# A change to a kernel

A Trainium2 kernel in raw Bass. Each change is traced through the code before it is run; then its result is given, and at the end why.

## The inputs

From the reference program:

~~~python
D_MODEL = 1024
BATCH = 1
SEQ = 256
DEPTH = 2
GRID_W = 64
CTX_LEN = 256
HEAD_DIM = 64
N_SLOTS = D_MODEL // HEAD_DIM
CONV_CH = D_MODEL // 2
CONV_W = 3
NA_HEADS = N_SLOTS // 2
NA_ROWS = 8
NA_COLS = 16
SWA_HEADS = N_SLOTS // 2
SWA_KV_HEADS = max(1, SWA_HEADS // 4)
SWA_WINDOW = 128
BLOCK = 128
DIFF_HEADS = N_SLOTS // 4
D_FF = 256 * math.ceil(8 * D_MODEL / 3 / 256)
N_EXPERTS = 8
TOP_K = 2
D_FF_EXPERT = D_FF // 2
ROPE_THETA = 10000.0
EPS = 1e-6
NEG = -1e30
N_EVEN = (DEPTH + 1) // 2
N_ODD = DEPTH // 2
NA_W = NA_HEADS * HEAD_DIM
EV_Q = 3 * CONV_CH + NA_W
EV_KV = 2 * NA_W
EV_OUT = CONV_CH + NA_W
C_Q = SWA_HEADS * HEAD_DIM
C_KV = SWA_KV_HEADS * HEAD_DIM
D_QK = DIFF_HEADS * 2 * HEAD_DIM
D_V = DIFF_HEADS * 2 * HEAD_DIM
OD_Q = C_Q + D_QK
OD_KV = 2 * C_KV + D_QK + D_V
OD_OUT = C_Q + D_V
DEPTH_2 = 1
A_HEAD_DIM = 64
A_HEADS_PER_GROUP = 4
A_GROUPS = ((128, 1), (512, 4), (2048, 16))
A_HEADS = A_HEADS_PER_GROUP * len(A_GROUPS)
B_HEADS = 8
B_NOPE = 64
def setup_inputs(seed=0):
    out = dict(first_inputs(seed))
    for name, value in second_inputs(seed + 1).items():
        if name != "x":
            out[name + "_2"] = value
    return out
def setup_inputs(seed=0):
    import zlib
    import numpy as np
    out = dict(_drawn_inputs(seed))
    spreads = {}
    factors = {'ev_q_g': 8.0,
     'ev_k_g': 8.0,
     'ev_rpb': 8.0,
     'od_cq_g': 8.0,
     'od_ck_g': 8.0,
     'od_sink': 8.0,
     'od_dq_g': 8.0,
     'od_dk_g': 5.448,
     'od_lam_q1': 3.032,
     'od_lam_k2': 5.406,
     'b_gate_2': 8.0,
     'mla_q_norm_2': 3.251,
     'od_subln_g': 3.112}
    for name, (base, spread) in spreads.items():
        noise = np.random.default_rng([zlib.crc32(name.encode()), seed]).standard_normal(out[name].shape)
        drawn = base * np.exp(spread * noise) if base else spread * noise
        out[name] = jnp.asarray(drawn.astype(out[name].dtype))
    for name, factor in factors.items():
        out[name] = (out[name] * factor).astype(out[name].dtype)
    return out
~~~

## The kernel

This version passes the check below. Parts that the changes do not touch are left out, as marked.

~~~python
import itertools
import math
from collections import Counter
from contextlib import ExitStack
import numpy as np
import concourse.bass as bass
from concourse import mybir
F32 = mybir.dt.float32
R32 = mybir.dt.float32r
U32 = mybir.dt.uint32
I32 = mybir.dt.int32
ALU = mybir.AluOpType
ACT = mybir.ActivationFunctionType
AX = mybir.AxisListType
D = 1024
# ... lines 16 to 94 left out
    def then_inc(self, sem, n):
        return self
# ... lines 97 to 126 left out
class Book:
    def __init__(self):
        self.at, self.now, self.sems, self.counting, self.by = {}, Counter(), {}, True, {}
    def did(self, name, *key, by=1):
        sem = SEM_OF.get(name, name)
        self.now[sem] += by
        if self.counting:
            assert (name, *key) not in self.at, (name, key)
            assert self.by.setdefault(sem, self.engine) == self.engine, (name, sem)
            self.at[name, *key] = sem, self.now[sem]
        assert self.at[name, *key] == (sem, self.now[sem]), (name, key)
        return self.sems.get(sem), by
# ... lines 139 to 141 left out
class Due:
    def __init__(self, book, past=()):
        self.book, self.past = book, dict(past)
    def __call__(self, *events):
        if self.book.counting:
            return []
        out = {}
        for event in events:
            sem, at = self.book.at[event]
            if self.past.get(sem, 0) < at:
                self.past[sem] = out[sem] = at
        return [(self.book.sems[sem], at) for sem, at in out.items()]
    def inner(self):
        return Due(self.book, self.past)
class Weight:
    def __init__(self, name, shape, at=None, turned=False):
        self.name, self.at, self.turned = name, [(0, n) for n in shape] if at is None else at, turned
    def __getitem__(self, idx):
        idx = idx if isinstance(idx, tuple) else (idx,)
        spans, out = list(self.at), []
        for span in spans:
# ... lines 163 to 169 left out
            else:
                lo, hi, _ = want.indices(b - a)
# ... lines 172 to 182 left out
class Packed:
    def __init__(self):
        self.start, self.size, self.blocks = {}, Counter(), {}
    def place(self, w):
# ... lines 187 to 206 left out
def _build(nc, ctx, I, cst_d, scr_d, out_d, packed):
    W = {name: Weight(name, SHAPES[name]) for name in WEIGHTS}
    book = Book()
    did = book.did
# ... lines 211 to 237 left out
    WORK = SLOT0 + 3 * 4096
    slot_raw, slot_lo, slot_hi, slot_sum = [], [], [], []
    def slot(col):
# ... lines 241 to 249 left out
    CB = cols("silu_rows", CB0, 2048)
# ... lines 251 to 267 left out
    slot_e = [slot(WORK + n) for n in (0, 4096, 14336, 18432, 22528)]
# ... lines 269 to 363 left out
    place, bank_of, emptied = {}, {}, {}
# ... lines 365 to 399 left out
    NORM = {
        "a": dict(after="x", free=[],
                  xs=[V[:, 0:1024], V[:, 1024:2048]] + XSa, tm=TMa, out=AT4a, tiles=4, mod=[
            groups("n1a", sc1, sh1, 0), groups("n1a", sc1, sh1, 1)]),
        "f": dict(after=("o", 0), free=[("prod", "o", 0, 1, 3), ("res", ("o", 0), 1, 3)],
                  xs=XSf * 2, tm=TMf, out=AT4f, tiles=4, mod=[
            groups("n2a", sc2, sh2, 0), groups("n2a", sc2, sh2, 1)]),
        "o": dict(after=("ff2", 1), free=[("prod", "ff2", 1, 1, 3), ("res", ("ff2", 1), 1, 3)],
                  xs=XSo * 2, tm=TMo, out=AT4o, tiles=4, mod=[
            groups("n1b", sc1b, sh1b, 0), groups("n1b", sc1b, sh1b, 1)]),
        "s": dict(after="moe", free=[("moe_h", 0), ("moe_h", 1)],
                  xs=XSs, tm=TMs, out=AT2s, tiles=2, mod=[((lambda k: col("norm_mix_pre_2", k)), None, [("vt",)])]),
        "t": dict(after="mix", free=[("post", "mix", t, h) for t in range(2) for h in range(2)],
# ... lines 413 to 441 left out
        return [(name, i // 24, i // 3 % 8, i % 3)] if i >= 0 else []
    def next_tiles(at, *events):
# ... lines 444 to 450 stand in the diff
    def again(e, at, body):
        for s, n in at["due"](("flag",)):
            e.wait_ge(s, n)
        taken = e.value_load(FLG[0:1, 0:1], min_val=0, max_val=1)
        outer, before = at["due"], Counter(book.now)
        with e.If(taken == 1):
            at.update(due=outer.inner(), gate="again")
            body(1)
            at.update(due=outer, gate="")
        with e.Else():
            for name, n in list(book.now.items()):
                if n > before[name]:
                    if before[name]:
                        e.wait_ge(book.sems.get(name), before[name])
                    e.sem_inc(book.sems.get(name), n - before[name])
# ... lines 466 to 478 left out
            self.n, self.pre, self.sink, self.diff, self.skew = n, pre, sink, diff, skew
            self.total = sum(k[1] for k in qk[0][1])
# ... lines 481 to 487 stand in the diff
                    self.slot_of[i, x] = c % len(p)
                    self.held[i, x] = c - len(p)
                    c += 1
            self.order = [(i, x) for i, u in enumerate(units) for x in range(len(u.qk))]
# ... lines 492 to 495 left out
        def P(self, i, x):
            return self.p[self.slot_of[i, x]][:, 0:self.units[i].total]
        def PT(self, i):
            return self.pt[i % len(self.pt)][:, 0:self.units[i].total]
    HEADS = {}
    def prob(st, i):
        return ("pmix", st, i) if HEADS[st].units[i].diff else ("exp", st, i, 0)
    def turned(st, i):
        return ("ptc_a" if i % 2 else "ptc_v", st, i)
    def p_free(st, i, x):
        c = HEADS[st].held[i, x]
        if c < 0:
            return []
        j, y = HEADS[st].order[c]
        return [("pmix", st, j) if y else ("turn", st, j)]
    def l0_units():
        out = []
        for t in range(4):
            for h in range(8):
# ... lines 515 to 528 left out
                pre += [("v_a" if j % 2 else "v_v", "l0", j) for j in range(4)]
# ... lines 530 to 532 left out
    HEADS["a0"] = Heads(l0_units(), 3, Pa, PTa,
# ... lines 534 to 563 left out
    HEADS["a1"] = Heads(l1_units(), 2, [XN[0], XN[1], XR[0], XR[1], XR[3], TC, TS], XT,
# ... lines 565 to 579 left out
    HEADS["a2"] = Heads(dil_units(), 3, Ps, PTs, {(t, 1): (YA[t], 2, OAT, t * 128) for t in range(2)})
# ... lines 581 to 591 left out
    HEADS["a3"] = Heads(mla_units(), 3, Ps, PTs, {t: (YBs[t], 4, OBT, t * 128) for t in range(2)})
    over = {
        "a0": dict(fresh=[("clo", 3)], masks=[], out_free=[("clo", 3)]),
        "a1": dict(fresh=[("ht", "dk", 3), ("olo", "dk", 3), ("orot", "dk", 3)], masks=[("l1",)],
                   out_free=[("prod", "od", "dk", 3)]),
        "a2": dict(fresh=[("gate", 3, 1), *normed_lo("s", 0)], masks=[("msk2",)], out_free=[("gate", 3, 1)]),
        "a3": dict(fresh=[("pv", "a2", 23), ("latl", 1, 1)], masks=[], out_free=[("gate", 3, 1)]),
# ... lines 599 to 604 stand in the diff
        return [("fhi", st, group), ("flo", st, group)]
    CH = ((0, 512), (512, 512), (1024, 384))
    CONV = ((512, "c"), (1024, "u"), (0, "g"))
    ODD = ((0, 512, "cq"), (512, 512, "dq"), (1792, 512, "dv"), (1024, 256, "ckv"), (1280, 512, "dk"))
    def tensor_program(e):
        due = Due(book)
        state = dict(tile=0, due=due, gate="", sums=iter(()))
        open_slots, turn_of = [0, 1, 2] + slot_e, Counter()
        last_in, after_slot, holder = {}, {}, {}
        def done(name, *key):
            if book.counting:
                place[name, *key] = state["tile"]
            return did(name, *key)
        def use(src, k, n, gate=""):
            i = state["tile"]
            state["tile"] += 1
            if book.counting:
                s = min(open_slots, key=lambda s: last_in.get(s, s - 100))
                packed.place(src)
                TILES.append(Tile(src, k, n, s, last_in.get(s), gate))
                last_in[s] = i
            t = TILES[i]
            for s, n_ in state["due"](("hi", i), ("lo", i)):
                e.wait_ge(s, n_)
            return t, t.hi(), t.lo()
        def sums(p, jj):
            l, part = MODS[p][:2]
            o = part * D + jj * 256
            i = state["tile"]
            state["tile"] += 1
            if book.counting:
                src = W["ada_w"][l, :, o:o + 256].t()
                packed.place(src)
                s = min(open_slots, key=lambda s: last_in.get(s, s - 100))
                TILES.append(Tile(src, 2, 1024, s, last_in.get(s), ""))
                TILES[i].sums, TILES[i].done = (p, jj), ("msum", p, jj)
# ... lines 641 to 647 stand in the diff
        def consumed(t, *event):
            t.done = event
            for p, jj in itertools.islice(state["sums"], 1):
                sums(p, jj)
        RINGS = {"8": range(8), "6": range(6), "5": range(5), "4": range(4), "7": (0, 1, 2, 3, 4, 6, 7), "o": (6, 7),
                 "m": (5,), "y": (4, 5, 6, 7)}
        def take(ring, *key):
            r = RINGS[ring]
            b = r[turn_of[ring] % len(r)]
            turn_of[ring] += 1
            if book.counting:
                bank_of[key] = b
            for s, n in state["due"](*emptied.get(holder.get(b), ())):
                e.wait_ge(s, n)
            holder[b] = key
            return PS[b]
# ... lines 664 to 671 left out
        def proj(key, x, nt, K, src, n, ready, ring="8", stop=True):
            bs = [take(ring, *key, t) for t in range(nt)]
            kc = 2048 // n
            for k0 in range(0, K, kc):
                m = min(kc, K - k0)
                tile, hi, lo = use(src[k0 * 128:(k0 + m) * 128, :], m, n)
                for t in range(nt):
                    for k in range(k0, k0 + m):
                        for s, n_ in state["due"](*ready(t, k)):
# ... lines 681 to 689 left out
                    consumed(tile, "prod", *key, nt - 1)
            return bs
        def feat(key, x, src, f0, m, ntok, ready, ring):
            tile, hi, lo = use(src[:, f0 * 128:(f0 + m) * 128], KT, m * 128)
            per = 512 // ntok
            for j in range(m):
                if j % per == 0:
                    b = take(ring, *key, j // per)
                o = (j % per) * ntok
                for k in range(KT):
                    for s, n in state["due"](*ready):
# ... lines 701 to 705 left out
            consumed(tile, "prod", *key, (m - 1) // per)
        def mod_product(p, hf, kh, ring="m"):
            l, part = MODS[p][:2]
            at = part * D + hf * 512
            if kh == 0:
                take(ring, "mod", p, hf)
            b = bank("mod", p, hf)
            tile, hi, lo = use(W["ada_w"][l, kh * 512:kh * 512 + 512, at:at + 512], 4, 512)
            for s, n in state["due"](("stq_hi",), ("stq_lo",)):
                e.wait_ge(s, n)
            for k in range(4):
                for i, w in enumerate((hi, lo)):
# ... lines 718 to 721 left out
        def mod_spread(p, hf, ring):
            g = GROW[(2 * p + hf) % 2][0:5, :]
            for s, n in state["due"](("grow", p, hf), (f"bias{(2 * p + hf) % 2}", p, hf), ("cst",)):
                e.wait_ge(s, n)
            sel = cst[0:5, SEL:SEL + 256].rearrange("p (v c) -> p v c", v=2)[:, :, 0]
            b = take(ring, "spread", p, hf)
# ... lines 728 to 730 left out
        def norm_turn(N, p):
            w = NORM[N]
            for k0 in range(0, KT, 2):
                b = take("6", "nt", N, p, k0)
                for k in (k0, k0 + 1):
                    for t in range(2):
                        for s, n in state["due"](xn(N, 2 * p + t)):
                            e.wait_ge(s, n)
                        o = (k - k0) * 256 + t * 128
                        m = tr(b[:, o:o + 128], w["xs"][2 * p + t][:, k * 128:(k + 1) * 128])
                m.then_inc(*done("nt", N, p, k0))
# ... lines 742 to 747 stand in the diff
                        e.wait_ge(s, n)
                    for x, (q, keys) in enumerate(u.qk):
                        b = take("5", "score", st, i, x)
                        at = 0
                        for kap, kn, mask in keys:
                            by_pe = mask is not None and u.skew
# ... lines 754 to 762 left out
                if A.has(j):
                    b = take("5", "turn", st, j)
                    for s, n in state["due"](prob(st, j)):
# ... lines 766 to 771 left out
                if A.has(j):
                    u = A.units[j]
                    if u.first:
                        take("o", "o", st, u.group)
                    for s, n in state["due"](turned(st, j)):
# ... lines 777 to 783 left out
                if A.has(j) and A.units[j].last:
                    g = A.units[j].group
                    y, nc_ = A.fin[g][:2]
                    b = take("5", "fin", st, g)
                    for s, n in state["due"](("fy", st, g)):
                        e.wait_ge(s, n)
# ... lines 790 to 795 stand in the diff
                e.wait_ge(s, n_)
            for c in range(n):
# ... lines 798 to 800 left out
        for g, (p, hf) in enumerate(first):
# ... lines 802 to 806 left out
        if book.counting:
            del open_slots[3:]
        for p in range(2):
            norm_turn("a", p)
# ... lines 811 to 817 stand in the diff
            head_turn(("q", t), XQ[t], 4, [("hn", "q", t)])
        proj(("l0", "k"), x4(AT4a), 4, KT, w_ev[:, 2048:2560], 512, rdy("a"))
        for jj in range(2):
            for c0, nm in CONV:
                feat(("conv", nm, jj), AT4a, w_ev[:, c0:c0 + 512], 2 * jj, 2, 512, normed("a", 0) + normed("a", 1), "8")
# ... lines 823 to 829 stand in the diff
        r0 = lambda t, k: [("chi", k), ("clo", k)] if k < 4 else fin_done("a0", t)
        for half in range(2):
            proj(("o", 0, half), y0, 4, KT, W["ev_w_out"][0][:, half * 512:half * 512 + 512], 512, r0, "6")
        for p in range(2):
            norm_turn("f", p)
# ... lines 835 to 841 stand in the diff
            for f0 in range(0, 11, 2):
                m = min(2, 11 - f0)
                feat(("ff1", blk, f0), AT4f, W["ffn_w1"][0][:, bs], f0, m, 512, nf, "7")
                feat(("ff3", blk, f0), AT4f, W["ffn_w3"][0][:, bs], f0, m, 512, nf, "7")
            if blk == 0:
                gate_rows(5)
            for half in range(2):
                proj(("ff2", blk, half), x4(HIDf), 4, 11, W["ffn_w2"][0][bs, half * 512:half * 512 + 512], 512,
                     lambda t, k: [("fhh", blk, k), ("fhl", blk, k)], "7")
        if book.counting:
# ... lines 852 to 858 stand in the diff
                for t in range(2):
                    head_turn(("cq", t), XR[t], 4, [("orot", "cq", t)])
# ... lines 861 to 868 left out
        gate_rows(10)
        gate_rows(11)
# ... lines 871 to 874 left out
        for k0 in range(0, KT, 2):
            b = take("6", "mt", k0)
# ... lines 877 to 883 left out
        b = take("6", "router")
# ... lines 885 to 891 left out
        b = take("6", "rank")
# ... lines 893 to 900 left out
        def gather(r, ex):
            b = take("8", "gp", r, ex)
            for t in range(2):
                for s, n in state["due"](("hot", r, ex, t)):
# ... lines 905 to 907 left out
            for kb in range(2):
                b = take("8", "gx", r, ex, kb)
                for s, n in state["due"](*[(f, t) for f in ("mxh", "mxl") for t in range(2)]):
# ... lines 911 to 1002 left out
        for n in range(4):
# ... lines 1004 to 1008 left out
            for t in range(2):
# ... lines 1010 to 1012 left out
                m.then_inc(*done("gate", n, t))
# ... lines 1014 to 1019 left out
        for t in range(2):
            for w, src in (("q", QTMS[t]), ("k", KTMS[t])):
                for hb in range(2):
                    b = take("8", "mqt", w, t, hb)
# ... lines 1024 to 1040 left out
        if book.counting:
            open_slots.remove(slot_s)
        norm_turn("t", 0)
        if book.counting:
# ... lines 1045 to 1048 left out
        yb = [take("y", "mlp2", t, half) for t in range(2) for half in range(2)]
        for k0 in range(0, 32, 2):
            tile, hi, lo = use(W["w_ff2_2"][k0 * 128:(k0 + 2) * 128, :], 2, D)
# ... lines 1052 to 1060 left out
            if k0 < 30:
                m.then_inc(*done("mlp2p", k0))
                consumed(tile, "mlp2p", k0)
# ... lines 1064 to 1070 stand in the diff
            for i, t in next_tiles(at, *events):
                if t.sums:
                    continue
                for s, n in due((f"raw{t.slot}", i)):
                    e.wait_ge(s, n)
                e.activation(t.hi(), t.raw(), ACT.Copy).then_inc(*did("hi", i))
# ... lines 1077 to 1091 left out
        def norm_turned(N, p):
            w = NORM[N]
            sc, sh, gains = w["mod"][p]
            for k0 in range(0, KT, 2):
                feed(("nt", N, p, k0))
                c = p * 4 + k0 // 2
                if k0 % 4:
                    for s, n in due(("nt", N, p, k0), *gains, *(tm_free(N, c)), *w["tm_free"]):
                        e.wait_ge(s, n)
                    for k in (k0, k0 + 1):
                        o = slice((k - k0) * 256, (k - k0) * 256 + 256)
                        i_ = bank("nt", N, p, k0)[:, o]
                        if sh is None:
# ... lines 1105 to 1116 left out
        def attend(st):
            A = HEADS[st]
            for i in A.steps():
# ... lines 1120 to 1157 left out
                if A.has(j) and A.units[j].last:
                    g = A.units[j].group
                    _, nc_, dst, t0 = A.fin[g]
                    feed(("fin", st, g))
                    high("fhi", (st, g), dst[0][:, 0:nc_, t0:t0 + 128], v3(bank("fin", st, g)[:, 0:nc_ * 128], nc_),
                         ("fin", st, g), *A.out_free)
        e.dma_start(cst, cst_d[:, 0:NCORE]).then_inc(*did("cst", by=16))
# ... lines 1165 to 1180 stand in the diff
            norm_square("a", g)
# ... lines 1182 to 1187 stand in the diff
            feed(("prod", "l0", w, t))
            c = (4 if w == "k" else 0) + t
            for s, n in due(("prod", "l0", w, t), *([("hrd", *l0_head(c - 2))] if c > 1 else normed_lo("a", 1))):
                e.wait_ge(s, n)
            e.activation(TMa[c % 2], bank("l0", w, t), ACT.Square).then_inc(*did("hsq", w, t))
# ... lines 1193 to 1197 left out
        for t in range(4):
            feed(("prod", "l0", "v", t))
            if t % 2:
                for s, n in due(("prod", "l0", "v", t), ("nt", "a", 0, 6)):
                    e.wait_ge(s, n)
                e.activation(V3[:, t, :], bank("l0", "v", t), ACT.Copy).then_inc(*did("v_a", "l0", t))
                empties(("l0", "v", t), ("v_a", "l0", t))
# ... lines 1205 to 1208 left out
        for jj in range(2):
            for _, nm in CONV[0:2]:
                feed(("prod", "conv", nm, jj, 1))
            if jj == 0:
                for t in range(4):
                    head_hi("k", t, KT3)
            for j in (2 * jj, 2 * jj + 1):
                feed(("prod", "conv", "u", jj, j % 2))
                for s, n in due(("prod", "conv", "c", jj, j % 2), *([("cu", j - 2)] if j > 1 else [])):
                    e.wait_ge(s, n)
                e.activation(GC[:, (j % 2) * 512:(j % 2 + 1) * 512], bank("conv", "c", jj, j % 2),
                             ACT.Copy).then_inc(*did("cg", j))
# ... lines 1221 to 1226 stand in the diff
                feed(("prod", "o", 0, half, t))
        norm_square("f", 0)
# ... lines 1229 to 1235 left out
        at["slots"].add(slot_f)
        for blk in range(2):
            for f0 in range(0, 11, 2):
# ... lines 1239 to 1241 left out
                for j in range(m):
# ... lines 1243 to 1245 left out
                    e.activation(SILf[(blk * 11 + k) % 3], bank("ff1", blk, f0, j),
                                 ACT.Silu).then_inc(*did("fsil", blk, k))
# ... lines 1248 to 1257 left out
        for i, nm in enumerate(("od_cq_g", "od_ck_g", "od_dq_g", "od_dk_g")):
            e.dma_start(GAIN[:, i * 64:(i + 1) * 64], I[nm].broadcast_to([128, 64])).then_inc(*did("l1", "g", i, by=16))
        for i, nm in enumerate(("od_lam_q1", "od_lam_k1", "od_lam_q2", "od_lam_k2")):
            e.dma_start(LV[:, i * 64:(i + 1) * 64], I[nm].broadcast_to([128, 64])).then_inc(*did("l1", "v", i, by=16))
        e.dma_start(SUBG, I["od_subln_g"].broadcast_to([128, 128])).then_inc(*did("l1", "sub", by=16))
        e.dma_start(SNK, I["od_sink"].broadcast_to([128, 8])).then_inc(*did("l1", "snk", by=16))
        e.dma_start(MSK, cst_d[:, SWAM:SWAM + 512]).then_inc(*did("l1", by=16))
# ... lines 1265 to 1315 left out
        e.dma_start(CM, cst_d[:, NCORE:NCORE + NMOE]).then_inc(*did("rw", "cm", by=16))
        e.dma_start(RW, I["moe_router"][0].rearrange("(k p) e -> p k e", p=128)).then_inc(*did("rw", by=16))
# ... lines 1318 to 1349 left out
        def silu(r, ex, c):
# ... lines 1351 to 1354 left out
            e.activation(SILm[(3 * ex + c) % 2][:, 0:fw], bank("h1", r, ex, c)[:, 0:fw],
                         ACT.Silu).then_inc(*did("hsil", r, ex, c))
# ... lines 1357 to 1387 left out
        e.dma_start(BG[0:1, :], I["b_gate_2"].rearrange("(o n) -> o n", o=1)).then_inc(*did("bg", "row", by=16))
        e.dma_start(PG, I["norm_mix_post_2"].rearrange("(o n) -> o n", o=1).broadcast_to([128, D])).then_inc(
# ... lines 1390 to 1454 left out
        e.dma_start(MSK2, cst_d[:, DILM:DILM + 1536]).then_inc(*did("msk2", by=16))
# ... lines 1456 to 1499 left out
        e.dma_start(PG2, I["norm_mlp_post_2"].rearrange("(o n) -> o n", o=1).broadcast_to([128, D])).then_inc(
            *did("pg2", by=16))
# ... lines 1502 to 1505 left out
        at["slots"].add(slot_t)
# ... lines 1507 to 1514 left out
        for k0 in range(0, 30, 2):
            feed(("mlp2p", k0))
# ... lines 1517 to 1523 stand in the diff
            at["chain"] += 1
            return did("v", at["chain"])
        def linked():
            return due(("v", at["chain"]))
# ... lines 1528 to 1538 stand in the diff
            for s, n in due((f"raw{t.slot}", i), ("cb",), *gm_free(p)):
                e.wait_ge(s, n)
            for c in range(2):
                for v in range(nv):
                    k = 2 * jj + c
                    x = GM_OF[p][:, v * 8 + k:v * 8 + k + 1] if gate else MODT_OF[p][:, 2 * k + v:2 * k + v + 1]
                    junk = slot_sum[t.slot][:, (c * nv + v) % 2 * 1024:(c * nv + v) % 2 * 1024 + 1024]
                    m = e.scalar_tensor_tensor(out=junk, in0=slot_raw[t.slot][:, c * 1024:c * 1024 + 1024], scalar=1.0,
                                               in1=CB[:, v * D:(v + 1) * D], op0=ALU.mult, op1=ALU.mult, accum_out=x)
                    if (c, v) == (1, nv - 1):
                        m.then_inc(*did("msum", p, jj))
                    elif v == nv - 1:
# ... lines 1551 to 1556 stand in the diff
            bias = VT[:, VROW["ada_b"] + l * 48 + part * 8:VROW["ada_b"] + l * 48 + part * 8 + 8]
            for s, n in due(("msum", p, 3)):
                e.wait_ge(s, n)
            if gate:
                x, b3 = v3(GM_OF[p][:, 0:8 * nv], nv), bias.rearrange("p (o k) -> p o k", o=1).broadcast_to([128, nv, 8])
            else:
                x = MODT_OF[p].rearrange("p (k v) -> p k v", v=2)[:, :, 0:nv]
                b3 = bias.rearrange("p (k o) -> p k o", o=1).broadcast_to([128, 8, nv])
            e.tensor_tensor(x, x, b3, ALU.add).then_inc(*did("gsum" if gate else "spr", p))
        def gate_rows(p):
            n_ = 8 * MODS[p][3]
            feed(("gt", p))
            for s, n in due(("gt", p), *([("gw", past_gate(p))] if past_gate(p) else [])):
                e.wait_ge(s, n)
            e.tensor_copy(G16[0:n_, :], bank("gt", p)[0:n_, 0:128]).then_inc(*did("gcp", p))
            empties(("gt", p), ("gcp", p))
# ... lines 1573 to 1580 left out
        def norm_scale(N, t):
            means("nms", (N, t), SS[:, t:t + 1], D, ("nsq", N, t))
# ... lines 1583 to 1590 left out
        def norm_turned(N, p):
            w = NORM[N]
            sc, sh, gains = w["mod"][p]
            for k0 in range(0, KT, 2):
                feed(("nt", N, p, k0))
                c = p * 4 + k0 // 2
                if k0 % 4 == 0:
                    for s, n in due(("nt", N, p, k0), *gains, *(tm_free(N, c)), *w["tm_free"]):
                        e.wait_ge(s, n)
                    for k in (k0, k0 + 1):
                        o = slice((k - k0) * 256, (k - k0) * 256 + 256)
                        i_ = bank("nt", N, p, k0)[:, o]
                        if sh is None:
# ... lines 1604 to 1721 left out
        def attend(st):
            A = HEADS[st]
            for i in A.steps():
                if A.has(i):
                    u = A.units[i]
                    for x, (_, keys) in enumerate(u.qk):
# ... lines 1728 to 1732 left out
                        for _, kn, mask in keys:
                            if mask is not None and not u.skew:
# ... lines 1735 to 1742 left out
                        if u.sink is not None:
# ... lines 1744 to 1747 left out
                    if u.diff:
# ... lines 1749 to 1759 left out
                        e.tensor_scalar(p1, p1, one, None, ALU.mult).then_inc(*link())
                        for s, n in linked():
# ... lines 1762 to 1767 stand in the diff
                    for s, n in due(("turn", st, j), *([("pv", st, j - 2)] if j > 1 else []), *A.fresh):
                        e.wait_ge(s, n)
# ... lines 1770 to 1775 left out
                if A.has(j) and A.units[j].last:
                    g = A.units[j].group
                    _, nc_, dst, t0 = A.fin[g]
                    feed(("fin", st, g))
# ... lines 1780 to 1785 stand in the diff
            e.tensor_tensor(tmp, bk, g, ALU.mult).then_inc(*did("rt", stage, half, t))
        e.memset(EXPO, -0.5).then_inc(*did("z_e"))
        feed()
        low("stq_lo", (), STQ[:, :, 2:4], SM[:, 24:40].rearrange("p (v k) -> p k v", v=2), STQ[:, :, 0:2], ("stq_hi",))
        at["ahead"] = 4
# ... lines 1791 to 1796 left out
        at["ahead"] = 2
# ... lines 1798 to 1801 left out
        def l0_norm(w, t):
            feed(("prod", "l0", w, t))
            c = (4 if w == "k" else 0) + t
            head_norm((w, t), bank("l0", w, t), 8, 64, TMa[c % 2], SSN[c], XQ[t], ("prod", "l0", w, t),
                      *([("qlo", "q", t)] if w == "k" else [("nt", "a", 1, 6)]))
            empties(("l0", w, t), ("hn", w, t))
# ... lines 1808 to 1818 left out
        for t in range(4):
            feed(("prod", "l0", "v", t))
            if t % 2 == 0:
                for s, n in due(("prod", "l0", "v", t), ("nt", "a", 1, 6)):
                    e.wait_ge(s, n)
                e.tensor_copy(V3[:, t, :], bank("l0", "v", t)).then_inc(*did("v_v", "l0", t))
                empties(("l0", "v", t), ("v_v", "l0", t))
# ... lines 1826 to 1831 left out
        for jj in range(2):
            for _, nm in CONV[0:2]:
                feed(("prod", "conv", nm, jj, 1))
            if jj == 0:
                for t in range(4):
                    l0_turned("k", t, KT3)
            for j in (2 * jj, 2 * jj + 1):
# ... lines 1839 to 1841 left out
                feed(("prod", "conv", "u", jj, j % 2))
                for s, n in due(("cg", j), ("prod", "conv", "u", jj, j % 2), ("z_cu",),
                                *([("cw", j - 1)] if j else [])):
                    e.wait_ge(s, n)
                e.tensor_tensor(CU3[:, :, 1:257], two(g), two(bank("conv", "u", jj, j % 2)), ALU.mult).then_inc(*did("cu", j))
                empties(("conv", "u", jj, j % 2), ("cu", j))
# ... lines 1848 to 1858 left out
                feed(("prod", "conv", "g", jj, j % 2))
                for s, n in due(("cw", j), ("prod", "conv", "g", jj, j % 2)):
                    e.wait_ge(s, n)
# ... lines 1862 to 1869 stand in the diff
                c = half * 4 + t
                gated(("o", 0), half, t, bank("o", 0, half, t),
                      GBC[:, (t // 2) * D + half * 512:(t // 2) * D + half * 512 + 512], TMPa[c % 4],
# ... lines 1873 to 1882 left out
        at["slots"].add(slot_f)
        for blk in range(2):
# ... lines 1885 to 1897 left out
            if blk == 0:
                gate_rows(5)
            for half in range(2):
                for t in range(4):
                    feed(("prod", "ff2", blk, half, t))
                    before = [("res", ("ff2", blk), 0, t)] if half else [("res", ("ff2", 0), 1, t)] if blk else []
                    gated(("ff2", blk), half, t, bank("ff2", blk, half, t),
                          GBC[:, (t // 2) * D + half * 512:(t // 2) * D + half * 512 + 512], TMPf[t],
# ... lines 1906 to 2163 left out
        for t in range(2):
            for s, n in due(("acc", 1, 7, t, 0), ("acc", 1, 7, t, 1), *spr(11)):
                e.wait_ge(s, n)
            e.tensor_tensor(MACC[t], MACC[t], GBC[:, D:2 * D], ALU.mult).then_inc(*link())
# ... lines 2168 to 2346 left out
    def gpsimd_program(e):
        at = dict(due=Due(book))
        due = at["due"]
        def bias(p, hf):
# ... lines 2351 to 2355 left out
            e.dma_start(GROW[i][4:5, :], I["ada_b"][l:l + 1, o:o + 512]).then_inc(*did(f"bias{i}", p, hf, by=16))
        def gate_rows(p):
            n_ = MODS[p][3]
            rows = scr_d["gates"][p, 0:n_ * D]
            for s, n in due(("gcp", p)):
                e.wait_ge(s, n)
            e.dma_start(rows.rearrange("(r c) -> r c", c=128), G16[0:8 * n_, :]).then_inc(*did("gw", p, by=16))
            for s, n in due(("gw", p), *row_free(p)):
                e.wait_ge(s, n)
            e.dma_start(MODS[p][2], rows.rearrange("(o n) -> o n", o=1).broadcast_to([128, n_ * D])).then_inc(
                *did("sprb", p, by=16))
# ... lines 2367 to 2385 left out
        e.dma_start(RP[0:120, 48:79], I["ev_rpb"][0].rearrange("h r c -> (h r) c")).then_inc(*did("rp1", by=16))
        for s, n in due(("rp1",)):
            e.wait_ge(s, n)
        e.dma_start(scr_d["bias"], RP[0:120, :]).then_inc(*did("rp2", by=16))
# ... lines 2390 to 2416 left out
        for c, (kind, t) in enumerate(ODD_UNITS):
            w_, g = (128, 1) if kind == "ckv" else (512, dict(cq=0, dq=2, dk=3)[kind])
            nh = w_ // 64
            rsqrt("hrs", (kind, t), SSN[c % 8][:, 0:nh], ("hms", kind, t))
            if t < 2:
# ... lines 2422 to 2425 left out
                for r in range(2):
                    tab = TS5[:, g, t, :, r, :].rearrange("p (o q) f -> p o q f", o=1).broadcast_to([128, nh, 2, 16])
                    m = e.tensor_tensor(t4[:, :, :, r, :], x4[:, :, :, 1 - r, :], tab, ALU.mult)
                m.then_inc(*did("orp", kind, t))
        gate_rows(10)
        gate_rows(11)
        for g in (2, 3):
            rsqrt("hrs", ("fin", g), SSN[g][:, 0:4], ("hms", "fin", g))
        for half in range(2):
            for t in range(2):
                residual(("o", 1), half, t, HEADS["a1"].p[half * 2 + t])
# ... lines 2437 to 2443 left out
        for t in range(2):
            kpe = KPE[:, t * 32:(t + 1) * 32].rearrange("p (o f) -> p o f", o=1).broadcast_to([128, 8, 32])
# ... lines 2446 to 2454 left out
    def sync_program(e):
        at = dict(tile=0, due=Due(book), gate="")
        def load_tiles(upto):
            while at["tile"] < upto and TILES[at["tile"]].gate == at["gate"]:
                i = at["tile"]
                t = TILES[i]
                for s, n in at["due"](*([TILES[t.prev].done] if t.prev is not None else lent.get(t.slot, []))):
                    e.wait_ge(s, n)
                w_ = t.k * t.n
# ... lines 2464 to 2470 stand in the diff
            for rr in range(2):
                for h in range(8):
# ... lines 2473 to 2475 left out
                    e.dma_start(o, src).then_inc(*did("brev", *([] if (i, rr, h) == (1, 1, 7) else [i, rr, h]), by=16))
        load_tiles(len(TILES))
        again(e, at, lambda r: load_tiles(len(TILES)))
        load_tiles(len(TILES))
        for t in range(2):
            for s, n in at["due"](*h_done("mlp", t)):
                e.wait_ge(s, n)
            e.dma_start(out_d[0, t * 128:(t + 1) * 128, :], h_t[t]).then_inc(*did("out", t, by=16))
        for s, n in at["due"](("out", 1)):
            e.wait_ge(s, n)
    book.engine = "tensor"
    tensor_program(Count())
    book.engine = "sync"
    sync_program(Count())
    book.engine = "scalar"
    scalar_program(Count())
    book.engine = "vector"
    vector_program(Count())
    book.engine = "gpsimd"
    gpsimd_program(Count())
    book.start(nc, ctx)
    block = ctx.enter_context(nc.Block())
    @block.tensor
    def _(e):
        tensor_program(e)
    @block.sync
    def _(e):
        sync_program(e)
    @block.scalar
    def _(e):
        scalar_program(e)
    @block.vector
    def _(e):
        vector_program(e)
    @block.gpsimd
    def _(e):
        gpsimd_program(e)
def kernel(**inputs):
# ... lines 2514 to 2527 left out
    scr_d = {"bias": nc.dram_tensor("bias_scratch", (120, 128), F32, kind="Internal").ap(),
             "gates": nc.dram_tensor("gate_scratch", (12, 2 * D), F32, kind="Internal").ap()}
# ... lines 2530 to 2535 left out
~~~

## The check

Each version is built for the chip and then run in the instruction-level simulator with its race detector on. The run must end, and the outputs must be finite and agree with the reference within bounds. A version can fail by a data race, a semaphore race, a deadlock, NaN or inf, wrong values, a read of memory that it has not written, or a refusal by the build. The simulator fills memory that was never written with NaN and refuses most reads of bytes that still belong to an earlier tile.

## Change 1, to the kernel above

~~~diff
--- before.py
+++ after.py
@@ -444,7 +444,7 @@
         n = max([place[event] for event in events], default=0)
         while at["tile"] < len(TILES):
             i, t = at["tile"], TILES[at["tile"]]
-            if t.gate != at["gate"] or t.slot not in at["slots"] or i >= n + at["ahead"] or (t.prev is not None and t.prev > n - 2):
+            if t.gate != at["gate"] or t.slot not in at["slots"] or i >= n + at["sums" if t.sums else "ahead"] or (t.prev is not None and t.prev > n - 2):
                 return
             at["tile"] += 1
             yield i, t
@@ -481,7 +481,7 @@
     class Heads:
         def __init__(self, units, lag, p, pt, fin):
             self.units, self.lag, self.p, self.pt, self.fin = units, lag, p, pt, fin
-            self.slot_of, self.held = {}, {}
+            self.slot_of, self.held, self.sums, self.gates = {}, {}, {}, {}
             c = 0
             for i, u in enumerate(units):
                 for x in range(len(u.qk)):
@@ -599,6 +599,9 @@
     }
     for st, w in over.items():
         HEADS[st].fresh, HEADS[st].masks, HEADS[st].out_free = w["fresh"], w["masks"], w["out_free"]
+    for n, (p, jj) in enumerate((p, jj) for p in (2, 3, 4) for jj in range(4)):
+        HEADS["a0"].sums[1 + n * 9 // 4] = [(p, jj)]
+    HEADS["a0"].gates = {16: 2}
     for u in HEADS["a0"].units:
         u.n = [u.n]
     def fin_done(st, group):
@@ -641,7 +644,7 @@
                 last_in[s] = i
         def gate_rows(p):
             n = 8 * MODS[p][3]
-            b = take("6", "gt", p)
+            b = take("m", "gt", p)
             for s, n_ in state["due"](("gsum", p)):
                 e.wait_ge(s, n_)
             tr(b[0:n, 0:128], GM_OF[p][:, 0:n]).then_inc(*done("gt", p))
@@ -742,6 +745,8 @@
         def attend(st):
             A = HEADS[st]
             for i in A.steps():
+                for p, jj in A.sums.get(i, ()):
+                    sums(p, jj)
                 if A.has(i):
                     u = A.units[i]
                     for s, n in state["due"](*u.pre):
@@ -790,6 +795,8 @@
                     for c in range(nc_):
                         m = tr(b[:, c * 128:(c + 1) * 128], y[:, c * 128:(c + 1) * 128])
                     m.then_inc(*done("fin", st, g))
+                if i in A.gates:
+                    gate_rows(A.gates[i])
         def head_turn(key, src, n, ready, ring="8"):
             b = take(ring, "ht", *key)
             for s, n_ in state["due"](*ready):
@@ -811,7 +818,6 @@
         x4 = lambda A: (lambda k, t: sub(A, slice(None), k, slice(t * 128, (t + 1) * 128)))
         rdy = lambda N: (lambda t, k: normed(N, t // 2))
         w_ev = W["ev_w_in"][0]
-        state["sums"] = iter([(p, jj) for p in (2, 3, 4) for jj in range(4)])
         proj(("l0", "q"), x4(AT4a), 4, KT, w_ev[:, 1536:2048], 512, rdy("a"))
         proj(("l0", "v"), x4(AT4a), 4, KT, w_ev[:, 2560:3072], 512, rdy("a"))
         for t in range(4):
@@ -823,7 +829,6 @@
                 if jj == 0 and nm == "u":
                     for t in range(4):
                         head_turn(("k", t), XQ[t], 4, [("hn", "k", t)], "o")
-        gate_rows(2)
         attend("a0")
         y0 = lambda k, t: sub(YC, slice(None), k, slice(t * 128, (t + 1) * 128)) if k < 4 else \
             sub(YNT, slice(None), k - 4, slice(t * 128, (t + 1) * 128))
@@ -835,7 +840,7 @@
         if book.counting:
             open_slots.append(slot_f)
             lent[slot_f] = [("prod", "o", 0, 1, 3), ("res", ("o", 0), 1, 3)]
-        state["sums"] = iter([(p, jj) for p in (5, 6, 7, 8, 9) for jj in range(4)])
+        state["sums"] = iter([(p, jj) for p in (5, 6, 7, 8, 9, 10, 11) for jj in range(4)])
         nf = normed("f", 0) + normed("f", 1)
         for blk in range(2):
             bs = slice(blk * 1408, (blk + 1) * 1408)
@@ -852,7 +857,6 @@
             open_slots.remove(slot_f)
         for p in range(2):
             norm_turn("o", p)
-        state["sums"] = iter([(p, jj) for p in (10, 11) for jj in range(4)])
         for c0, w_, kind in ODD:
             proj(("od", kind), x4(AT4o), 2 if kind in ("cq", "dq") else 4, KT, W["od_w_in"][0][:, c0:c0 + w_], w_, rdy("o"))
             if kind == "dq":
@@ -1064,7 +1068,7 @@
             else:
                 consumed(tile, "prod", "mlp2", 1, 1)
     def scalar_program(e):
-        at = dict(tile=0, due=Due(book), gate="", ahead=2, slots={0, 1, 2, *slot_e})
+        at = dict(tile=0, due=Due(book), gate="", ahead=2, sums=2, slots={0, 1, 2, *slot_e})
         def due(*events):
             return at["due"](*events)
         def feed(*events):
@@ -1165,16 +1169,12 @@
         e.dma_start(VT[:, 0:sum(n for _, n in VECTORS)], I["vectors"]).then_inc(*did("vt", by=16))
         for t in range(4):
             e.dma_start(h_t[t], xs_d[t]).then_inc(*did("d_x", *([t] if t < 3 else []), by=16))
-        for v, x in enumerate((I["c"], I["c_ctx"].rearrange("(o n) -> o n", o=1))):
-            e.dma_start(CB[:, v * D:(v + 1) * D], x.broadcast_to([128, D])).then_inc(
-                *did("d_cb", *([] if v else [v]), by=16))
+        at["ahead"] = 1
+        feed()
         for s, n in due(("vt",)):
             e.wait_ge(s, n)
         e.activation(SM[:, 24:40], VT[:, 0:16], ACT.Silu).then_inc(*did("silu"))
         high("stq_hi", (), STQ[:, :, 0:2], SM[:, 24:40].rearrange("p (v k) -> p k v", v=2), ("silu",))
-        for s, n in due(("d_cb",)):
-            e.wait_ge(s, n)
-        e.activation(CB, CB, ACT.Silu).then_inc(*did("cb"))
         at["ahead"] = 4
         for g in range(4):
             feed(("mod", g // 2, g % 2, 1))
@@ -1182,6 +1182,9 @@
             if g % 2:
                 norm_scale("a", g)
         at["ahead"] = 2
+        for v, x in enumerate((I["c"], I["c_ctx"].rearrange("(o n) -> o n", o=1))):
+            e.dma_start(CB[:, v * D:(v + 1) * D], x.broadcast_to([128, D])).then_inc(
+                *did("d_cb", *([] if v else [v]), by=16))
         for p in range(2):
             norm_turned("a", p)
         def head_squares(w, t):
@@ -1221,6 +1224,9 @@
                 empties(("conv", "c", jj, j % 2), ("cg", j))
                 feed(("prod", "conv", "g", jj, j % 2))
                 high("chi", (j,), YC[0][:, j, :], TMa[j % 3], ("cv", j))
+        for s, n in due(("d_cb",)):
+            e.wait_ge(s, n)
+        e.activation(CB, CB, ACT.Silu).then_inc(*did("cb"))
         attend("a0")
         for half in range(2):
             for t in range(4):
@@ -1517,7 +1523,7 @@
         for half in range(2):
             post_square("mlp", lambda half, t: ("mlp2", t, half), half, JK, 16, ("prod", "mlp2", 1, 1))
     def vector_program(e):
-        at = dict(tile=0, due=Due(book), gate="", chain=0, ahead=2, slots={0, 1, 2, *slot_e})
+        at = dict(tile=0, due=Due(book), gate="", chain=0, ahead=2, sums=0, slots={0, 1, 2, *slot_e}, begun=None)
         def due(*events):
             return at["due"](*events)
         def link():
@@ -1528,11 +1534,17 @@
         def feed(*events):
             for i, t in next_tiles(at, *events):
                 if t.sums:
-                    summed(i, t)
+                    pump(9)
+                    at["begun"] = summed(i, t)
+                    if at["sums"]:
+                        pump(9)
                     continue
                 for s, n in due(("hi", i)):
                     e.wait_ge(s, n)
                 e.tensor_tensor(t.lo(), t.raw(), t.hi().bitcast(F32), ALU.subtract).then_inc(*did("lo", i))
+        def pump(n):
+            for _ in itertools.islice(at["begun"] or (), n):
+                pass
         def summed(i, t):
             p, jj = t.sums
             gate, nv = MODS[p][3], vectors_of(p)
@@ -1551,6 +1563,7 @@
                         m.then_inc(*link())
                         for s, n in linked():
                             e.wait_ge(s, n)
+                    yield
             if jj < 3:
                 return
             l, part = MODS[p][:2]
@@ -1762,6 +1775,7 @@
                             e.wait_ge(s, n)
                         e.scalar_tensor_tensor(out=p0, in0=p0, scalar=RD[:, u.n[0]:u.n[0] + 1], in1=p1, op0=ALU.mult,
                                                op1=ALU.subtract).then_inc(*did("pmix", st, i))
+                pump(2)
                 j = i - A.lag
                 if A.has(j) and j % 2 == 0:
                     feed(("turn", st, j))
@@ -1780,6 +1794,9 @@
                     low("flo", (st, g), dst[1][:, 0:nc_, t0:t0 + 128], v3(bank("fin", st, g)[:, 0:nc_ * 128], nc_),
                         dst[0][:, 0:nc_, t0:t0 + 128], ("fhi", st, g))
                     empties(("fin", st, g), ("flo", st, g))
+                if i in A.gates:
+                    pump(9)
+                    gate_rows(A.gates[i])
         def gated(stage, half, t, bk, g, tmp, *events):
             for s, n in due(*events):
                 e.wait_ge(s, n)
@@ -1862,8 +1879,9 @@
                 e.tensor_tensor(cv, cv, bank("conv", "g", jj, j % 2), ALU.mult).then_inc(*did("cv", j))
                 empties(("conv", "g", jj, j % 2), ("cv", j))
                 low("clo", (j,), YC[1][:, j, :], cv, YC[0][:, j, :], ("chi", j))
-        gate_rows(2)
         attend("a0")
+        pump(9)
+        at["sums"] = 2
         for half in range(2):
             for t in range(4):
                 feed(("prod", "o", 0, half, t))
@@ -2464,7 +2482,7 @@
                 src = bass.AP(tensor=I[t.src.name].tensor, offset=packed.place(t.src), ap=[[w_, 128], [1, w_]])
                 e.dma_start(slot_raw[t.slot][:, 0:w_], src).then_inc(*did(f"raw{t.slot}", i, by=16))
                 at["tile"] += 1
-        load_tiles(place["prod", "l0", "q", 0])
+        load_tiles(place["prod", "l0", "q", 0] + 1)
         for s, n in at["due"](("rp2",)):
             e.wait_ge(s, n)
         for i in range(2):
~~~

### Trace

1. Hunks in order.
- `next_tiles`: the limit for a sums tile becomes `at["sums"]`.
- `Heads`: dictionaries `sums` and `gates`. For a0, twelve sums (p 2,3,4 × jj 0..3) go to steps `1 + n * 9 // 4`, and gate 2 to step 16.
- Tensor: `gate_rows` moves from ring "6" to "m" (bank 5). `attend` issues sums at the step head and gates at the step end. The iterator for p 2,3,4 and the early `gate_rows(2)` go. The FFN iterator grows to p 5..11, and the (10, 11) iterator goes.
- Scalar: `sums=2`; `ahead=1` and `feed()` at the start; the CB load moves after the norm squares, its Silu to just before a0.
- Vector: `sums=0` and `begun`; `summed` becomes a generator driven by `pump`; gate 2 moves into a0; `sums` is 2 afterwards.
- Sync: the first load limit gains 1.

2. The schedule by hand: n=0..11 gives steps 1,3,5,7,10,12,14,16,19,21,23,25, all distinct, so no assignment overwrites another. a0 has 4×8 = 32 units, so step 25 exists if `steps()` covers the units (its body is left out, but every unit must be scored). Sum (2,3) is at step 7, before gate 2 at step 16. The other heads keep empty dictionaries.

3. Is the generator ever abandoned half done? With nv at most 2, c and v give four yields, and the tail for jj=3 runs on the fifth `next`. `pump(9)` exhausts that. Each new sums tile is preceded by `pump(9)` in `feed`, so (2,0) ends before (2,1) begins. For (4,3), the last one, `pump(9)` follows `attend("a0")`. With `sums` at 2, `feed` pumps to the end at once. Nothing stays open.

4. Does suspending it lose an order? The non-final products do `m.then_inc(*link())`, wait on `linked()`, and only then yield. The final one increments `msum`; the tail waits `("msum", p, 3)` before `tensor_tensor(x, x, b3, ...)`. The skill's vector page says that the per-op DRAIN does not make a same-engine read after write safe, and that a semaphore does; here each has one. Junk halves alternate and are reused only after those waits. The chain counter may be advanced by attend code between yields, but `linked()` is read straight after its own `link()`. The next tile's junk goes to its own slot, and that slot's prior readers are covered by sync's wait on `TILES[t.prev].done` and the raw wait.

5. Does `sums=0` starve the weights behind a sums tile? Tile i is taken once an event has place at least i+1. The tensor's `sums(p, jj)` increments `state["tile"]` before the step's events, so a turn or score event of that step has place above i. Vector's `feed` on the score event of that step then takes it. Only a0 holds sums while the limit is 0, and no attention instruction waits on a weight tile. After step 25 the output projection tiles follow, and later feeds with larger places take them at `ahead`. The `t.prev > n - 2` test: with three slots prev is i-3 and n is i+1, so it does not block. Scalar skips sums tiles without waiting.

6. Can gate 2 at step 16 deadlock? Tensor, at the end of step 16, waits `("gsum", 2)`. Vector took (2,3) around step 7, and it issues its tail at latest when (3,0) begins, around step 10. The `gsum` wait is thus satisfied by earlier vector work. Vector then runs `pump(9)` and `gate_rows`, waiting on `gt`. Tensor reaches it after its step-16 score, turn and pv, and vector's step-16 work precedes its gate too. The place of gt 2 includes (3,3), added at step 16's head; that sum waits on `raw`. Its slot's previous sum is already issued, so sync can load it. No cycle appears in the printed lines. The position of gpsimd's `gate_rows(2)`, and whether gpsimd does a0 work after it, is left out.

7. Is bank 5 free in a0? Attention takes "5" (banks 0 to 4) and "o" (6 and 7). The FFN's ring "7" is (0,1,2,3,4,6,7), so `gate_rows(5)` does not meet it either. `take` waits on `emptied` of the previous holder, whichever ring took it, and `empties(("gt", p), ("gcp", p))` protects the next one. The transpose writes `b[0:n, 0:128]`, fp32, and vector copies after `gt`. No same-bank access is unordered.

8. CB: who writes it before its first read? The two broadcasts increment `d_cb`; scalar waits `("d_cb",)` (the last of the pair), applies Silu, and increments `cb`. `summed` waits on `("cb",)`. No sum is now issued before a0: the iterator at the l0 projections was removed, and `state["sums"]` starts as `iter(())`. Vector blocks on `cb` only inside a0, and scalar issues it before its own `attend`. CB was already live from the start, so a later first write meets no other owner.

9. Are p 10 and 11 all emitted in the FFN? Per block there are 12 `feat` tiles and, at K=11 with kc=4, 3×2 = 6 `proj` tiles: 36 tiles against 28 sums, if each tile reaches `consumed` (part of `proj` is left out). p=5 takes the first four, before `gate_rows(5)`. p=10 begins at the 21st tile, in block 1, after `gate_rows(5)` on both tensor and vector, so a `gm_free` wait on gate 5 is met. Could 11 wait on gate 10? The ODD list had 2+2+2+1+2 = 9 tiles for 8 sums before `gate_rows(10)`, so such a wait would have hung before; it does not exist. The GM addresses are left out.

10. Startup: `feed()` with ahead 1 and n=0 takes tile 0 only, whose `prev` is None; sync loads it unprompted. Vector's first `feed()` wants hi 0 and 1; hi 1 follows `stq_hi`, at ahead 4, with no vector wait before it on scalar. The sync limit: two q tiles plus one earlier interleaved sum made three; now two plus 1 is three again. The third tile's slot predecessor precedes q, so the load does not depend on `rp2`.

11. Readers of 3 and 4: norm f waits on the gains events, which rest on the `spr` events that the tail issues by the `pump(9)` after a0, before vector's `norm_turned("f")`. `GM_OF[2]` is filled later than before but read only by gate 2 after `gsum`, and `GBC` is read after `sprb` by way of `gw`.

12. Weighing: no printed line leaves a hole. The riskiest access is the suspended accumulation in `summed` with its delayed `gsum`; `for s, n in linked(): e.wait_ge(s, n)` ahead of `yield`, and the `pump(9)` calls, close it. Remaining doubt lies in gpsimd's unseen order around gate 2 (a hang) and the unseen GM placement. The forecast is that it passes.

Verdict before the run: it passes the check (chance of passing: 80 in 100).

### Result

The version passed the check. It also gave the right result on a Trainium2 chip.

## Why change 1 passed

A near version deadlocked:

~~~text
DeadlockException: Deadlock detected!
simulate(): machine quiescent with 48 timeline(s) still parked — deadlock:
  core 0 I-1114: parked on SemWait { wait: SyncWait { sync_type: semaphore, id: 157, ant_name: Some("s_conv_v"), wait_mode: sem_ge_imm, wait_value: Some(9), wait_reg: None }, receive_overhead_ns: 29 }
  core 0 I-12406: parked on SemWa
~~~

From that version to this one:

~~~diff
--- before.py
+++ after.py
@@ -445,5 +445,5 @@
         while at["tile"] < len(TILES):
             i, t = at["tile"], TILES[at["tile"]]
-            if t.gate != at["gate"] or t.slot not in at["slots"] or i >= n + at["ahead"] or (t.prev is not None and t.prev > n - 2):
+            if t.gate != at["gate"] or t.slot not in at["slots"] or i >= n + at["sums" if t.sums else "ahead"] or (t.prev is not None and t.prev > n - 2):
                 return
             at["tile"] += 1
@@ -1069,5 +1069,5 @@
                 consumed(tile, "prod", "mlp2", 1, 1)
     def scalar_program(e):
-        at = dict(tile=0, due=Due(book), gate="", ahead=2, slots={0, 1, 2, *slot_e})
+        at = dict(tile=0, due=Due(book), gate="", ahead=2, sums=2, slots={0, 1, 2, *slot_e})
         def due(*events):
             return at["due"](*events)
@@ -1524,5 +1524,5 @@
             post_square("mlp", lambda half, t: ("mlp2", t, half), half, JK, 16, ("prod", "mlp2", 1, 1))
     def vector_program(e):
-        at = dict(tile=0, due=Due(book), gate="", chain=0, ahead=2, slots={0, 1, 2, *slot_e}, begun=None)
+        at = dict(tile=0, due=Due(book), gate="", chain=0, ahead=2, sums=0, slots={0, 1, 2, *slot_e}, begun=None)
         def due(*events):
             return at["due"](*events)
@@ -1537,5 +1537,5 @@
                     pump(9)
                     at["begun"] = summed(i, t)
-                    if at["ahead"]:
+                    if at["sums"]:
                         pump(9)
                     continue
@@ -1880,8 +1880,7 @@
                 empties(("conv", "g", jj, j % 2), ("cv", j))
                 low("clo", (j,), YC[1][:, j, :], cv, YC[0][:, j, :], ("chi", j))
-        at["ahead"] = 0
         attend("a0")
         pump(9)
-        at["ahead"] = 2
+        at["sums"] = 2
         for half in range(2):
             for t in range(4):
~~~

The weakest place is the vector queue before a0. `summed` waits on `("cb",)`, and the scalar queue now gives `cb` only after its conv loop, where `high("chi", (j,), ...)` waits on `("cv", j)` from vector. Vector must therefore not start the first a0 sum while conv work is still owed.

What keeps it right is `i >= n + at["sums" if t.sums else "ahead"]` with `sums=0` on vector. If T is the last conv weight tile, the last conv events have place at most T+1, and the first sum is tile T+1. With 0, `i >= n` returns; only an event of a0 step 1 or later lets it through, by which time vector has issued all its conv work and passed its wait on `("chi", 3)`, so the scalar queue needs only `d_cb` to issue `cb`.

The near version used `ahead`, still 2 during conv, setting 0 only just before `attend("a0")`. Then T+1 < T+1+2, so vector could take the sum in a conv `feed`, and `if at["ahead"]: pump(9)` ran it at once. Vector waits on `cb`, scalar on `cv`: a cycle. The wait on `s_conv_v` at 9 fits a queue waiting for conv work that vector still owes; the message as shown is cut off inside its second wait. The rule, that each queue stops at its own unmet wait, comes from the code.

The trace in hindsight. The forecast was right, but the trace did not close the real risk. Step 8 came nearest: it says vector blocks on `cb` "only inside a0", which is true, yet it argues from the tensor order and gives no limit on vector's look-ahead. Step 5 examined `sums=0` only for starvation, not as the guard. Step 12 ranks the suspended accumulation as riskiest instead. Step 4 is false in one detail: only the product with `v == nv - 1` of the first column takes the `elif` with `link()` and its wait, so with nv at 2 the products with v = 0 yield with neither; this does no harm, since the products write separate columns, the junk half is reused only after that wait, and the tail waits on `msum`. Recounted: the twelve sum steps, 36 FFN tiles against 28 sums and 9 ODD tiles agree. Step 8's ownership of CB, step 6's gpsimd order and step 9's GM addresses and `gm_free` rested on left-out lines; the pass settles them for the simulator, and the right chip result shows no harm in that run.

To carry over. When a change moves an event's producer later on one queue, check how far ahead another queue's look-ahead can reach work that waits on it, especially while the producer's queue still needs that other queue.
